# A change to a kernel

A Trainium2 kernel in raw Bass. Each change is traced through the code before it is run; then its result is given, and at the end why.

## The inputs

From the reference program:

~~~python
D_MODEL = 1024
BATCH = 1
SEQ = 256
DEPTH = 2
N_A_LAYERS = DEPTH // 2
N_B_LAYERS = DEPTH - N_A_LAYERS
A_HEADS = 8
A_HEAD_DIM = 128
A_WIDTH = A_HEADS * A_HEAD_DIM
A_CONV = 4
A_CHUNK = 64
B_HEADS = 16
B_GROUPS = 2
B_HPG = B_HEADS // B_GROUPS
B_HEAD_DIM = 64
B_WIDTH = B_HEADS * B_HEAD_DIM
N_BRANCH = 3
L_CMP = 32
CMP_STRIDE = 16
CMP_HIDDEN = 256
L_SLC = 64
N_SEL = 16
WINDOW = 512
Q_BLOCK = 64
NUM_BUCKETS = 32
MAX_DISTANCE = 128
EPS = 1e-6
NEG_INF = -1e30
SEL_BOOST = 1e9
CHUNK = 64
N_MIXERS = 2
N_SB_LAYERS = (DEPTH + 1) // 2
N_RG_LAYERS = DEPTH // 2
SB_HEADS = 16
SB_HEAD_DIM = D_MODEL // SB_HEADS
Q_BLOCK_2 = 128
RG_WIDTH = D_MODEL
RG_BLOCKS = 16
RG_BLOCK_DIM = RG_WIDTH // RG_BLOCKS
RG_CONV = 4
RG_C = 8.0
D_FF = 4 * D_MODEL
_drawn_inputs = setup_inputs
def setup_inputs(seed=0):
    out = dict(first_inputs(seed))
    for name, value in second_inputs(seed + 1).items():
        if name != "x":
            out[name + "_2"] = value
    return out
def setup_inputs(seed=0):
    import zlib
    import numpy as np
    out = dict(_drawn_inputs(seed))
    spreads = {}
    factors = {'rel_bias': 4.528,
     'ada_b': 2.994,
     'norm_g': 6.985,
     'a_onorm_g': 8.0,
     'kv_norm_g': 8.0,
     'cmp_pos_k': 8.0,
     'cmp_pos_v': 8.0,
     'cmp_k_w1': 4.197,
     'cmp_k_w2': 4.169,
     'norm_mix_2': 5.027,
     'norm_mlp_2': 3.659,
     'rg_conv_b_2': 5.342,
     'rg_b_a_2': 64.0,
     'rg_b_x_2': 49.05,
     'norm_final_2': 7.561}
    for name, (base, spread) in spreads.items():
        noise = np.random.default_rng([zlib.crc32(name.encode()), seed]).standard_normal(out[name].shape)
        drawn = base * np.exp(spread * noise) if base else spread * noise
        out[name] = __import__('jax').numpy.asarray(drawn.astype(out[name].dtype))
    for name, factor in factors.items():
        out[name] = (out[name] * factor).astype(out[name].dtype)
    return out
~~~

## The kernel

This version passes the check below. Parts that the changes do not touch are left out, as marked.

~~~python
from contextlib import ExitStack
import numpy as np
import concourse.bass as bass
from concourse import mybir
F32 = mybir.dt.float32
F32R = mybir.dt.float32r
BF16 = mybir.dt.bfloat16
ALU = mybir.AluOpType
ACT = mybir.ActivationFunctionType
AX = mybir.AxisListType.X
P = 128
T = 256
MT = T // P
D = 1024
KC = D // P
# ... lines 16 to 21 left out
BH, BG, HD = 16, 2, 64
# ... lines 23 to 25 left out
NCMP = (T - L_CMP) // CMP_STRIDE + 1
CMP_HID = 256
DFF = 4 * D
FFG = 512
NFFG = DFF // FFG
# ... lines 31 to 86 left out
        src = w.rearrange("(c p) n -> p c n", p=P)[:, k0:k0 + nk, cols]
        out.append((kind, name, src, nk, src.shape[2]))
    def ada(layer, n):
        for half in range(2):
            rows(f"ada{layer}", I["ada_w"][layer], slice(n * 512, (n + 1) * 512), 4 * half, 4, "ada")
    def token_major(name, w, cols):
        for half in range(2):
# ... lines 94 to 111 left out
        for half in range(2):
# ... lines 113 to 134 left out
        down = I["mlp_w2_2"][layer].rearrange("(c p) n -> p c n", p=P)
# ... lines 136 to 153 left out
    def mark(self, ins):
        ins.then_inc(self.sem, 1)
        self.n += 1
    def settle(self):
        self.eng.wait_ge(self.sem, self.n)
    def link(self, ins):
        self.mark(ins)
        self.settle()
def build(nc, I, O, stop=99):
# ... lines 163 to 167 left out
    first_mm, last_mm = {}, {}
    for m, b in enumerate(mm_raw):
        first_mm.setdefault(blocks[b][1], m)
        last_mm[blocks[b][1]] = m
    with ExitStack() as ctx:
        def sb(name, shape, dt=F32, where=ctx):
            return where.enter_context(nc.sbuf_tensor("sb_" + name, shape, dt))
# ... lines 175 to 181 left out
        S = Semaphores()
        G = [ctx.enter_context(nc.psum_tensor(f"G{i}", [P, 512], F32)) for i in range(4)]
        TB = [ctx.enter_context(nc.psum_tensor(f"T{i}", [P, 512], F32)) for i in range(2)]
        X = [ctx.enter_context(nc.psum_tensor(f"X{i}", [P, 512], F32)) for i in range(2)]
# ... lines 186 to 189 left out
        w_lo = [sb(f"w_lo{i}", [P, BLK], F32R) for i in range(SPLIT_SLOTS)]
        hT_hi = sb("hT_hi", [P, KC, T], F32R)
        hT_lo = sb("hT_lo", [P, KC, T], F32R)
# ... lines 193 to 199 stand in the diff
        def const(name):
            at, n = CONST[name]
# ... lines 202 to 205 left out
        ident, ones, cum = const("ident"), const("ones"), const("cum")
        one_col, eps_col = ones[:, 0:1], const("eps")
        with ExitStack() as first:
            def fsb(name, shape, dt=F32):
                return sb(name, shape, dt, first)
            gate_bc = [fsb(f"gate_bc{i}", [P, D]) for i in range(2)]
            final_bc = fsb("final_bc", [P, D])
# ... lines 213 to 215 left out
            mod_scale = [fsb(f"mod_scale{i}", [P, KC]) for i in range(2)]
            mod_shift = [fsb(f"mod_shift{i}", [P, KC]) for i in range(2)]
# ... lines 218 to 317 left out
        kd = xpad[0][:, :, :].rearrange("p c t -> p (c t)")[:, 0:512].rearrange("p (h n) -> p h n", h=4)
        vT = xn[:, :, :].rearrange("p m d -> p (m d)").rearrange("p (h t) -> p h t", h=AH)
# ... lines 320 to 326 stand in the diff
        def four(ap):
            return ap.unsqueeze(1).to_broadcast([P, 4, P])
        def quad(bank):
# ... lines 330 to 348 left out
        def _(pool):
# ... lines 350 to 368 left out
            for i, w in enumerate(("rg_w_a_2", "rg_w_x_2")):
                src = I[w][0].rearrange("(c two) i j -> two i c j", two=2)
# ... lines 371 to 374 left out
        def _(act):
            ch = Chain(act, S["act_own"])
            n = {"fm": 0, "tm": 0}
            def split_hi(m):
# ... lines 379 to 382 left out
                if m >= SPLIT_SLOTS:
                    act.wait_ge(S["w_used"], m - SPLIT_SLOTS + 1)
                s = m % SPLIT_SLOTS
                nk, w = blocks[b][3:5]
                nc.scalar.activation(w_hi[s][:, 0:nk * w], raw[b % RAW_SLOTS][:, 0:nk * w], ACT.Copy).then_inc(S["w_hi"], 1)
            def log_exp_tables():
                act.preload_act_table_set("natural_log_exp_and_others")
            def norm_stats(r):
# ... lines 391 to 421 stand in the diff
            act.wait_ge(S["consts_in"], 16)
            norm_stats(0)
            for g in range(8):
                act.wait_ge(S["toep_done"], g + 1)
                nc.scalar.activation(toep[:, :, g * 32:(g + 1) * 32],
                                     G[g % 4][:, :].rearrange("p (j h) -> p h j", h=BH), ACT.Copy).then_inc(S["toep_out"], 1)
            act.wait_ge(S["toep_done"], 9)
            nc.scalar.activation(bias_cmp[:, :, :, :].rearrange("p q h n -> p q n h"),
                                 TB[0][:, 0:MT * NCMP * BH].rearrange("p (q n h) -> p q n h", q=MT, h=BH),
# ... lines 431 to 437 stand in the diff
            ch.link(nc.scalar.activation(bal[:, :, :], bal[:, :, :], ACT.Exp))
            nc.scalar.activation(bal[:, :, :], bal[:, :, :], ACT.Ln, bias=one_col).then_inc(S["ba_ln"], 1)
            nc.scalar.activation(expA[:, :], param("A_log"), ACT.Exp).then_inc(S["ba_ln"], 1)
            act.wait_ge(S["ba_sp"], 1)
            nc.scalar.activation(beta[:, :, :], basp[:, :, 0:8], ACT.Exp, scale=-1.0).then_inc(S["beta"], 1)
            def conv_silu(f):
                act.wait_ge(S["conv"], f + 1)
                dst = (qT, kT, vT)[f // 4]
# ... lines 446 to 482 left out
            for hg in range(2):
# ... lines 484 to 487 left out
                for m in range(MT):
                    act.wait_ge(S["d1T"], 2 * hg + m + 1)
                    nc.scalar.activation(dd[m][:, :, :], quad(X[m]), ACT.Copy).then_inc(S["d1"], 1)
                act.wait_ge(S["u0"], hg + 1)
                nc.scalar.activation(uu[:, :, :], quad(G[0]), ACT.Copy).then_inc(S["u0_sb"], 1)
                act.wait_ge(S["s1"], hg + 1)
                nc.scalar.activation(s1[:, :, :], quad(G[2]), ACT.Copy).then_inc(S["s1_sb"], 1)
                act.wait_ge(S["v1"], hg + 1)
                nc.scalar.activation(vn[:, :, :], quad(TB[0]), ACT.Copy).then_inc(S["v1_sb"], 1)
            act.wait_ge(S["o_sq"], 1)
            ch.link(nc.scalar.activation(onn[:, :], onn[:, :], ACT.Ln, scale=1.0 / 128, bias=eps_col))
            nc.scalar.activation(onn[:, :], onn[:, :], ACT.Exp, scale=-0.5).then_inc(S["o_rstd"], 1)
            if stop <= 1:
                return
# ... lines 502 to 510 stand in the diff
            act.wait_ge(S["w_used"], m0 + 1)
            for i in range(2):
                for g in range(BG):
                    src = X[0][g * HD:(g + 1) * HD, i * T:(i + 1) * T]
# ... lines 515 to 520 left out
            for br in range(2):
                act.wait_ge(S["w_used"], m0 + 2 + br)
                bank = X[(f0 + 1 + br) % 2]
# ... lines 524 to 546 left out
            for half in range(2):
                ins = nc.scalar.activation(kc_T[half * HD:(half + 1) * HD, :, :],
                                           TB[0][0:HD, 0:BG * NCMP].rearrange("p (g n) -> p g n", g=BG), ACT.Copy)
                ins.then_inc(S["cmp_k"], 1)
# ... lines 551 to 557 stand in the diff
                                 G[0][:, 0:96].rearrange("p (m n) -> p m n", m=MT), ACT.Tanh, scale=0.5)\
# ... lines 559 to 561 left out
            for f in range(4):
                m = first_mm["b_q"] + f
                act.wait_ge(S["w_used"], m + 1)
                nc.scalar.activation(qB[:, 2 * f:2 * f + 2, :], X[(f0 + f) % 2][:, :].rearrange("p (c t) -> p c t", c=2),
                                     ACT.Copy, scale=HD ** -0.5).then_inc(S["fm_out"], 1)
# ... lines 567 to 582 left out
            for h in range(BH + 1):
                if h < BH:
                    act.wait_ge(S["nmx"], h + 1)
                    for br in range(2):
                        for q in range(MT):
                            i = 2 * br + q
                            sl_ = slice(0, P) if q == 0 else slice(P, 3 * P)
                            ins = nc.scalar.activation(pr[h % 2][:, br, sl_], pr[h % 2][:, br, sl_], ACT.Exp,
                                                       bias=nmx[:, h % 2, i:i + 1], accum_out=esum[:, h, br, q:q + 1])
# ... lines 592 to 594 left out
                if h >= 1:
# ... lines 596 to 598 left out
                    nc.scalar.activation(pT[(h - 1) % 2][:, 0, :], TB[0][:, 0:384], ACT.Copy).then_inc(S["pT0"], 1)
# ... lines 600 to 608 stand in the diff
            for f in range(8):
                m = first_mm["sb_qk"] + f
                act.wait_ge(S["w_used"], m + 1)
                dst = (qS if f < 4 else kS)[:, 2 * (f % 4):2 * (f % 4) + 2, :]
                nc.scalar.activation(dst, X[(f0 + f) % 2][:, :].rearrange("p (c t) -> p c t", c=2), ACT.Copy,
                                     scale=HD ** -0.5 if f < 4 else 1.0).then_inc(S["fm_out"], 1)
                split_for(m)
            for b in range(2):
                m = first_mm["sb_v"] + 2 * b
                split_for(m)
                act.wait_ge(S["w_used"], m + 2)
# ... lines 620 to 626 left out
            for h in range(BH + 2):
                if h < BH:
                    act.wait_ge(S["z_min"], h + 1)
                    ch.link(nc.scalar.activation(es[h % 2][:, :, :], es[h % 2][:, :, :], ACT.Exp))
                    nc.scalar.activation(es[h % 2][:, :, :], es[h % 2][:, :, :], ACT.Ln, bias=one_col).then_inc(S["z_ln"], 1)
                if 1 <= h <= BH:
# ... lines 633 to 635 left out
                        act.wait_ge(S["sb_pv"], g - 1)
# ... lines 637 to 648 stand in the diff
                for g in range(NFFG + 1):
                    if g < NFFG:
                        m = mu if g == 0 else mu + 2 + 4 * (g - 1)
                        for n_ in range(2):
                            b = 2 * g + n_
                            act.wait_ge(S["w_used"], m + n_ + 1)
                            if b >= 2:
                                act.wait_ge(S["u_lo"], 2 * NFFG * layer + b - 1)
# ... lines 657 to 660 left out
                            if g >= 2 and n_ == 0:
                                act.wait_ge(S["w_used"], mu + 2 + 4 * (g - 1))
                            nc.scalar.activation(uT_hi[g % 2][:, 2 * n_:2 * n_ + 2, :], ur[b % 2][:, :, :],
                                                 ACT.Square).then_inc(S["u_hi"], 1)
# ... lines 665 to 675 stand in the diff
            transposed_hi("rg", scale=lambda k: param("mix1")[:, k:k + 1], after="down0")
            f0 = 27 + 16
            for f in range(8):
                m = first_mm["rg_in"] + f
                act.wait_ge(S["w_used"], m + 1)
                src = X[(f0 + f) % 2][:, :].rearrange("p (c t) -> p c t", c=2)
                if f < 4:
                    nc.scalar.activation(gT[:, 2 * f:2 * f + 2, :], src, ACT.Gelu_apprx_tanh).then_inc(S["fm_out"], 1)
# ... lines 684 to 688 left out
            for c in range(4):
                act.wait_ge(S["rg_gates"], c + 1)
                for k in (2 * c, 2 * c + 1):
                    for dst, bank, b in ((rr, G[c % 2], "rg_ba"), (ii, G[2 + c % 2], "rg_bx")):
                        ins = nc.scalar.activation(dst[:, k, :], bank[:, (k % 2) * T:(k % 2 + 1) * T], ACT.Sigmoid,
                                                   bias=param(b)[:, k:k + 1])
# ... lines 695 to 709 left out
            for c in range(4):
                sl2 = slice(2 * c, 2 * c + 2)
                act.wait_ge(S["rg_ratio"], c + 1)
                ch.link(nc.scalar.activation(th[:, sl2, :], th[:, sl2, :], ACT.Ln, scale=2.0))
                nc.scalar.activation(th[:, sl2, :], th[:, sl2, :], ACT.Exp, scale=0.5).then_inc(S["rg_mult"], 1)
            for c in range(4):
# ... lines 716 to 722 stand in the diff
            mlp_act(1, 6, 27 + 16 + 8)
            norm_stats(7)
        @block.vector
        def _(dve):
# ... lines 727 to 739 left out
            def ada_sum():
# ... lines 741 to 751 left out
                for c in range(4):
# ... lines 753 to 755 left out
                    else:
                        if c == 0:
                            dve.wait_ge(S["ada_used"], a)
                        ins = nc.vector.scalar_tensor_tensor(acc, w[:, c, :], csil[:, k:k + 1], acc, ALU.mult, ALU.add)
                    if c < 3:
# ... lines 761 to 768 stand in the diff
                dve.wait_ge(S["ada_cols"], layer + 1)
                ch.mark(nc.vector.tensor_tensor(mod_tmp[:, :], X[0][:, 8:16], param(f"ada_scale{layer}"), ALU.add))
                ch.mark(nc.vector.tensor_tensor(mod_shift[layer][:, :], X[0][:, 0:8], param(f"ada_shift{layer}"), ALU.add))
                ch.settle()
                nc.vector.scalar_tensor_tensor(mod_scale[layer][:, :], mod_tmp[:, :], 1.0, param(f"norm_g{layer}"),
                                               ALU.add, ALU.mult).then_inc(S["mod"], 1)
                dve.wait_ge(S["mod"], layer + 1)
            def transposed_lo(call, scale=None):
                for g in range(4):
                    j = 4 * TR[call] + g
# ... lines 779 to 815 stand in the diff
            third = [slice(i * BUCKETS, (i + 1) * BUCKETS) for i in range(3)]
            ch.link(nc.vector.tensor_copy(rb_part[:, 0, :], rb32[:, :]))
            ch.link(nc.vector.tensor_tensor(rb_left[:, 0, :], rb32[:, :], rb_part[:, 0, :], ALU.subtract))
# ... lines 819 to 953 left out
            for m in range(MT):
                nc.vector.tensor_tensor(xn[:, m, :], xn[:, m, :], zs[:, m, :], ALU.mult).then_inc(S["xn_ready"], 1)
# ... lines 956 to 959 left out
            def gate_row(layer):
                dve.wait_ge(S["gate_rows"], layer + 1)
                for i in range(2):
                    nc.vector.tensor_tensor(gate_bc[layer][:, i * 512:(i + 1) * 512], X[i][:, :],
# ... lines 964 to 997 stand in the diff
                for g in range(BG):
                    base = tok2[i][:, g, :]
                    for c in range(0, 16, 8):
                        src = base[:, 2 * c:2 * c + 16 * NCMP].rearrange("p (n x) -> p x n", x=16)[:, 0:16:2, :]
                        dst = win[i][:, c:c + 8, g, :]
# ... lines 1003 to 1111 left out
            for q in range(MT):
                nc.vector.tensor_tensor(xn[:, q, :], xn[:, q, :], sz[:, q, 2, :], ALU.add).then_inc(S["xn_ready"], 1)
# ... lines 1114 to 1131 stand in the diff
                split_for(first_mm["sb_qk"] + f)
            for b in range(4):
# ... lines 1134 to 1144 left out
            def sb_out(g):
                dve.wait_ge(S["sb_pv"], 4 * g + 4)
                for q in range(MT):
                    src = X[g % 2][:, :].rearrange("p (h q d) -> p q h d", h=4, q=MT)[:, q]
                    dst = xn[:, q, g * T:(g + 1) * T].rearrange("p (h d) -> p h d", h=4)
                    ins = nc.vector.tensor_copy(dst, src)
                    ins.then_inc(S["xn_ready"] if g == 3 else S["sb_out"], 1)
            z_first(0)
            for h in range(BH):
                if h + 1 < BH:
                    z_first(h + 1)
                z_second(h)
                if h >= 5 and h % 4 == 1:
# ... lines 1158 to 1173 stand in the diff
                    if g < NFFG:
                        m = mu if g == 0 else mu + 2 + 4 * (g - 1)
                        for n_ in range(2):
# ... lines 1177 to 1183 left out
                            nc.vector.tensor_tensor(uT_lo[g % 2][:, 2 * n_:2 * n_ + 2, :], usq[b % 2][:, :, :],
                                                    uT_hi[g % 2][:, 2 * n_:2 * n_ + 2, :].bitcast(F32), ALU.subtract)\
                                .then_inc(S["u_lo"], 1)
# ... lines 1187 to 1201 stand in the diff
            for i in range(2):
                nc.vector.memset(xp2[i][:, :, 0:CONV - 1], 0.0).then_inc(S["xp2_zero"], 1)
# ... lines 1204 to 1207 left out
            dve.wait_ge(S["lam_ln"], 1)
            ch.link(nc.vector.tensor_tensor(sl[:, :], nsl8[:, :], sl8[:, :], ALU.max))
# ... lines 1210 to 1215 stand in the diff
            for f in range(8):
                split_for(first_mm["rg_in"] + f)
# ... lines 1218 to 1220 left out
                for k in range(CONV):
                    for c in range(2):
                        kc = 2 * (f - 4) + c
                        acc = xc[:, kc, :]
                        src = xp2[f % 2][:, c, k:k + T]
# ... lines 1226 to 1253 left out
            for c in range(4):
                sl2 = slice(2 * c, 2 * c + 2)
# ... lines 1256 to 1272 stand in the diff
        def _(pe):
            n = {"fm": 0, "tm": 0, "mm": 0}
            dt32 = nc.tensor.matmul
            def transpose(out, x, one):
                return dt32(out, x, one, start=True, stop=True)
# ... lines 1278 to 1286 left out
                s, b = m % SPLIT_SLOTS, mm_raw[m]
                return m, slot_view(w_hi[s], b), slot_view(w_lo[s], b)
# ... lines 1289 to 1321 stand in the diff
                if g >= 4:
                    pe.wait_ge(S["toep_out"], g - 3)
# ... lines 1324 to 1337 left out
                ins.then_inc(S["ada_cols"], 1)
            pe.wait_ge(S["consts_in"], 16)
# ... lines 1340 to 1349 stand in the diff
            for f in range(12):
                if f >= 2:
                    pe.wait_ge(S["fm_out"], f - 1)
                feature_block(X[f % 2])
                if f == 0:
# ... lines 1355 to 1357 left out
                    dt32(TB[1][:, 16:24], ones, gdec[:, 0, :], start=True, stop=True).then_inc(S["gc_done"], 1)
# ... lines 1359 to 1452 left out
            def gate_rows(used):
                pe.wait_ge(S["ada_used"], used)
                for i in range(2):
                    ins = dt32(X[i][:, :], ones, ada_acc[:, 2 * D + i * 512:2 * D + (i + 1) * 512], start=True, stop=True)
# ... lines 1457 to 1470 stand in the diff
                    pe.wait_ge(S["fm_out"], 13)
                _, hi, lo = take()
                for k in range(KC):
                    passes(bank[:, 0:T], (hi[:, k, 0:P], lo[:, k, 0:P]), hT(k), k == 0, k == KC - 1)
                for m in range(MT):
                    for k in range(KC):
# ... lines 1477 to 1483 stand in the diff
                    _, hi, lo = take()
# ... lines 1485 to 1490 left out
                    ins.then_inc(S["w_used"], 1)
# ... lines 1492 to 1507 left out
            ada_columns(1, 20)
# ... lines 1509 to 1518 stand in the diff
                if f >= 2:
# ... lines 1520 to 1595 left out
            head_out(BH - 1)
# ... lines 1597 to 1611 stand in the diff
            pe.wait_ge(S["tm_out"], 10)
            def z_scores(h):
# ... lines 1614 to 1616 left out
                bank = G[h % 4]
# ... lines 1618 to 1623 left out
            def z_sums(h):
                pe.wait_ge(S["z_sp"], h + 1)
                bank, sp_ = G[h % 4], es[h % 2]
# ... lines 1627 to 1630 left out
            def sb_pv(h):
# ... lines 1632 to 1634 left out
                bank, w = X[(h // 4) % 2], ws[h % 2]
# ... lines 1636 to 1639 left out
                dt32(bank[:, o + HD:o + P], w[:, 2, :], vS[:, 1, vs_], start=False, stop=True).then_inc(S["sb_pv"], 1)
# ... lines 1641 to 1643 left out
            for h in range(BH):
# ... lines 1645 to 1647 left out
                if h >= 1:
# ... lines 1649 to 1662 stand in the diff
                        for n_ in range(2):
# ... lines 1664 to 1694 stand in the diff
                if c >= 2:
# ... lines 1696 to 1740 left out
    ins = {k: nc.dram_tensor(f"in_{k}", v.shape, mybir.dt.from_np(v.dtype), kind="ExternalInput").ap()
           for k, v in arrays.items()}
# ... lines 1743 to 1746 left out
~~~

## The check

Each version is built for the chip and then run in the instruction-level simulator with its race detector on. The run must end, and the outputs must be finite and agree with the reference within bounds. A version can fail by a data race, a semaphore race, a deadlock, NaN or inf, wrong values, a read of memory that it has not written, or a refusal by the build. The simulator fills memory that was never written with NaN and refuses most reads of bytes that still belong to an earlier tile.

## Change 1, to the kernel above

~~~diff
--- before.py
+++ after.py
@@ -193,7 +193,8 @@
         sb_mask = sb("sb_mask", [P, 3 * P], BF16)
         xres = sb("xres", [P, MT, D])
         xn = sb("xn", [P, MT, D])
-        ss = sb("ss", [P, MT])
+        ss = sb("ss", [P, 2, MT])
+        ss_half = sb("ss_half", [P, MT])
         lnss = sb("lnss", [P, MT])
         rstd = sb("rstd", [P, MT])
         tpair = [sb(f"tpair{i}", [P, 2, T]) for i in range(2)]
@@ -320,7 +321,11 @@
         block = ctx.enter_context(nc.Block())
         TR = {"h0": 0, "y0": 1, "kv": 2, "h1": 3, "y1": 4, "sb": 5, "o2": 6, "m0": 7, "rg": 8, "m1": 9}
         XN = {"h0": 2, "y0": 4, "kv": 6, "h1": 6, "y1": 8, "sb": 10, "o2": 12, "m0": 14, "rg": 16, "m1": 18}
-        XR = {1: 2, 2: 4, 3: 5, 4: 7, 5: 8, 6: 10, 7: 11}
+        XR = {r: 4 * r for r in range(1, 8)}
+        HALVES_FIRST = [(0, 0), (1, 0), (0, 1), (1, 1)]
+        TILES_FIRST = [(0, 0), (0, 1), (1, 0), (1, 1)]
+        def transposed_bank(call, g):
+            return (TB + (X if call in ("y0", "y1", "o2") else G[2:4]))[g]
         def slot_view(t, b):
             _, _, _, nk, n = blocks[b]
             return t[:, 0:nk * n].rearrange("p (c n) -> p c n", c=nk)
@@ -391,31 +396,39 @@
                 log_exp_tables()
                 if r == 0:
                     act.wait_ge(S["x_in"], 16)
-                else:
-                    act.wait_ge(S["x_ready"], XR[r])
-                for m in range(MT):
-                    ch.mark(nc.scalar.activation(xn[:, m, :], xres[:, m, :], ACT.Square, accum_out=ss[:, m:m + 1]))
-                ch.settle()
-                ch.link(nc.scalar.activation(lnss[:, :], ss[:, :], ACT.Ln, scale=1.0 / D, bias=eps_col))
-                nc.scalar.activation(rstd[:, :], lnss[:, :], ACT.Exp, scale=-0.5).then_inc(S["rstd"], 1)
-            def transposed_hi(call, scale=None, shifted=False, after=None):
+                for i, (m, half) in enumerate(HALVES_FIRST if r in (1, 2, 4, 6) else TILES_FIRST):
+                    if r > 0:
+                        act.wait_ge(S["x_ready"], XR[r] - 3 + i)
+                    cs = slice(half * 512, (half + 1) * 512)
+                    ch.link(nc.scalar.activation(xn[:, m, cs], xres[:, m, cs], ACT.Square, accum_out=ss[:, half, m:m + 1]))
+                    if half == 0:
+                        ch.mark(nc.scalar.activation(ss_half[:, m:m + 1], ss[:, 0, m:m + 1], ACT.Identity, scale=1.0 / D,
+                                                     bias=eps_col))
+                    else:
+                        ch.link(nc.scalar.activation(lnss[:, m:m + 1], ss[:, 1, m:m + 1], ACT.Ln, scale=1.0 / D,
+                                                     bias=ss_half[:, m:m + 1]))
+                        nc.scalar.activation(rstd[:, m:m + 1], lnss[:, m:m + 1], ACT.Exp, scale=-0.5).then_inc(S["rstd"], 1)
+            def transposed_hi(call, scale=None, shifted=None, after=None):
                 if after is not None:
                     act.wait_ge(S["w_used"], last_mm[after] + 1)
+                if shifted is not None:
+                    act.wait_ge(S["mod"], shifted + 1)
                 for g in range(4):
-                    j = 4 * TR[call] + g
-                    dst = hT_hi[:, 2 * g:2 * g + 2, :]
-                    if shifted:
-                        act.wait_ge(S["t_shifted"], 4 * (0 if call == "h0" else 1) + g + 1)
-                        ins = nc.scalar.activation(dst, tpair[g % 2][:, :, :], ACT.Copy)
+                    bank = transposed_bank(call, g)
+                    act.wait_ge(S["tr_done"], 4 * TR[call] + g + 1)
+                    if scale is None and shifted is None:
+                        ins = nc.scalar.activation(hT_hi[:, 2 * g:2 * g + 2, :], bank[:, :].rearrange("p (c t) -> p c t", c=2),
+                                                   ACT.Copy)
                     else:
-                        act.wait_ge(S["tr_done"], j + 1)
-                        if scale is None:
-                            ins = nc.scalar.activation(dst, TB[j % 2][:, :].rearrange("p (c t) -> p c t", c=2), ACT.Copy)
-                        else:
-                            for c in range(2):
-                                k = 2 * g + c
-                                ins = nc.scalar.activation(hT_hi[:, k, :], TB[j % 2][:, c * T:(c + 1) * T], ACT.Copy,
-                                                           scale=scale(k))
+                        for c in range(2):
+                            k = 2 * g + c
+                            src = bank[:, c * T:(c + 1) * T]
+                            if shifted is None:
+                                ins = nc.scalar.activation(hT_hi[:, k, :], src, ACT.Copy, scale=scale(k))
+                            else:
+                                ins = nc.scalar.activation(hT_hi[:, k, :], src, ACT.Identity,
+                                                           scale=mod_scale[shifted][:, k:k + 1],
+                                                           bias=mod_shift[shifted][:, k:k + 1])
                     ins.then_inc(S["hT_hi"], 1)
             act.wait_ge(S["params_in"], 16)
             nc.scalar.activation(csil[:, :], param("c"), ACT.Silu).then_inc(S["csil"], 1)
@@ -431,7 +444,7 @@
                                  ACT.Copy).then_inc(S["toep_out"], 1)
             split_hi(0)
             split_hi(1)
-            transposed_hi("h0", shifted=True)
+            transposed_hi("h0", shifted=0)
             split_hi(2)
             log_exp_tables()
             act.wait_ge(S["ba_min"], 1)
@@ -502,9 +515,10 @@
             transposed_hi("y0", scale=lambda k: param("onorm"), after="a_z")
             def split_for(m):
                 split_hi(m + 2)
-            for m in range(first_mm["a_out"], last_mm["a_out"] + 1):
+            for m in range(first_mm["a_out"], last_mm["a_out"]):
                 split_for(m)
             norm_stats(1)
+            split_for(last_mm["a_out"])
             transposed_hi("kv", scale=lambda k: param("kv_g")[:, k:k + 1], after="a_out")
             m0 = first_mm["kv"]
             f0 = 12
@@ -551,7 +565,7 @@
             act.wait_ge(S["cmp_kv"], 2)
             nc.scalar.activation(vc[:, :, :], TB[1][0:NCMP, 0:BG * HD].rearrange("p (g d) -> p g d", g=BG),
                                  ACT.Copy).then_inc(S["cmp_v"], 1)
-            transposed_hi("h1", shifted=True, after="kv")
+            transposed_hi("h1", shifted=1, after="kv")
             m = first_mm["b_gate"]
             act.wait_ge(S["w_used"], m + 1)
             nc.scalar.activation(gsig[:, :, :, :].rearrange("p m b h -> p m (b h)"),
@@ -600,9 +614,10 @@
             if stop <= 2:
                 return
             transposed_hi("y1", after="b_z")
-            for m in range(first_mm["b_out"], last_mm["b_out"] + 1):
+            for m in range(first_mm["b_out"], last_mm["b_out"]):
                 split_for(m)
             norm_stats(2)
+            split_for(last_mm["b_out"])
             norm_stats(3)
             transposed_hi("sb", scale=lambda k: param("mix0")[:, k:k + 1], after="b_out")
             f0 = 19
@@ -637,12 +652,13 @@
                     nc.scalar.activation(ws[g % 2][:, :, :], G[g % 4][:, 0:384].rearrange("p (c n) -> p c n", c=3),
                                          ACT.Exp).then_inc(S["w_exp"], 1)
             transposed_hi("o2", after="sb_v")
-            for m in range(first_mm["sb_o"], last_mm["sb_o"] + 1):
+            for m in range(first_mm["sb_o"], last_mm["sb_o"]):
                 split_for(m)
             if stop <= 3:
                 return
             def mlp_act(layer, norm, f0):
                 norm_stats(norm)
+                split_for(last_mm[("sb_o", "rg_o")[layer]])
                 transposed_hi(f"m{layer}", scale=lambda k: param(f"mlp{layer}")[:, k:k + 1],
                               after=("sb_o", "rg_o")[layer])
                 mu = first_mm[f"up{layer}"]
@@ -665,11 +681,13 @@
                     if g >= 1:
                         m = mu + 4 * g if g < NFFG else mu + 4 * NFFG - 2
                         split_for(m)
-                        split_for(m + 1)
+                        if g < NFFG:
+                            split_for(m + 1)
             mlp_act(0, 4, 27)
             if stop <= 4:
                 return
             norm_stats(5)
+            split_for(last_mm["down0"])
             act.wait_ge(S["lam_min"], 1)
             ch.link(nc.scalar.activation(sl8[:, :], sl[:, :], ACT.Exp))
             nc.scalar.activation(sl8[:, :], sl8[:, :], ACT.Ln, bias=one_col).then_inc(S["lam_ln"], 1)
@@ -716,7 +734,7 @@
                 sl2 = slice(2 * c, 2 * c + 2)
                 act.wait_ge(S["rg_y"], c + 1)
                 nc.scalar.activation(hT_hi[:, sl2, :], xc[:, sl2, :], ACT.Copy).then_inc(S["rg_hi"], 1)
-            for m in range(first_mm["rg_o"], last_mm["rg_o"] + 1):
+            for m in range(first_mm["rg_o"], last_mm["rg_o"]):
                 split_for(m)
             if stop <= 5:
                 return
@@ -761,8 +779,8 @@
                         ch.link(ins)
                 ins.then_inc(S["ada_used"], 1)
             def norm_apply(r):
-                dve.wait_ge(S["rstd"], r + 1)
                 for m in range(MT):
+                    dve.wait_ge(S["rstd"], MT * r + m + 1)
                     nc.vector.tensor_scalar(xn[:, m, :], xres[:, m, :], rstd[:, m:m + 1], None, ALU.mult)\
                         .then_inc(S["xn_ready"], 1)
             def modulation(layer):
@@ -779,37 +797,27 @@
                     dve.wait_ge(S["hT_hi"], j + 1)
                     if scale is None:
                         ins = nc.vector.tensor_tensor(hT_lo[:, 2 * g:2 * g + 2, :],
-                                                      TB[j % 2][:, :].rearrange("p (c t) -> p c t", c=2),
+                                                      transposed_bank(call, g)[:, :].rearrange("p (c t) -> p c t", c=2),
                                                       hT_hi[:, 2 * g:2 * g + 2, :].bitcast(F32), ALU.subtract)
                     else:
                         for c in range(2):
                             k = 2 * g + c
-                            ins = nc.vector.scalar_tensor_tensor(hT_lo[:, k, :], TB[j % 2][:, c * T:(c + 1) * T],
+                            ins = nc.vector.scalar_tensor_tensor(hT_lo[:, k, :], transposed_bank(call, g)[:, c * T:(c + 1) * T],
                                                                  scale(k), hT_hi[:, k, :].bitcast(F32),
                                                                  ALU.mult, ALU.subtract)
                     ins.then_inc(S["hT_lo"], 1)
             def shifted_lo(call, layer):
-                first = 4 * (0 if call == "h0" else 1)
-                def lo(g):
+                for g in range(4):
                     dve.wait_ge(S["hT_hi"], 4 * TR[call] + g + 1)
+                    for c in range(2):
+                        k = 2 * g + c
+                        ch.mark(nc.vector.tensor_scalar(tpair[g % 2][:, c, :], transposed_bank(call, g)[:, c * T:(c + 1) * T],
+                                                        mod_scale[layer][:, k:k + 1], mod_shift[layer][:, k:k + 1],
+                                                        ALU.mult, ALU.add))
+                    ch.settle()
                     nc.vector.tensor_tensor(hT_lo[:, 2 * g:2 * g + 2, :], tpair[g % 2][:, :, :],
                                             hT_hi[:, 2 * g:2 * g + 2, :].bitcast(F32), ALU.subtract)\
                         .then_inc(S["hT_lo"], 1)
-                for g in range(4):
-                    j = 4 * TR[call] + g
-                    dve.wait_ge(S["tr_done"], j + 1)
-                    for c in range(2):
-                        k = 2 * g + c
-                        ins = nc.vector.tensor_scalar(tpair[g % 2][:, c, :], TB[j % 2][:, c * T:(c + 1) * T],
-                                                      mod_scale[layer][:, k:k + 1], mod_shift[layer][:, k:k + 1],
-                                                      ALU.mult, ALU.add)
-                        if c == 0:
-                            ch.mark(ins)
-                        else:
-                            ins.then_inc(S["t_shifted"], 1)
-                    if g >= 1:
-                        lo(g - 1)
-                lo(3)
             for i in range(2):
                 nc.vector.memset(xpad[i][:, :, 0:CONV - 1], 0.0).then_inc(S["xpad_zero"], 1)
             dve.wait_ge(S["rb_in"], 48)
@@ -964,34 +972,32 @@
                                             gate_bc[layer][:, i * 512:(i + 1) * 512], ALU.add).then_inc(S["gate_sb"], 1)
             def split_for(m):
                 split_lo(m + 2)
-            def residual(n, m_last, pair, gate=None):
-                dve.wait_ge(S["w_used"], m_last + 1)
+            def residual(n, stage, pair, gate=None):
                 cs = slice(n * 512, (n + 1) * 512)
-                if gate is None:
-                    for m in range(MT):
-                        ins = nc.vector.tensor_tensor(xres[:, m, cs], xres[:, m, cs], G[2 * (pair % 2) + m][:, :], ALU.add)
-                        if m == 0:
-                            ch.mark(ins)
-                    ins.then_inc(S["x_ready"], 1)
-                    return
                 for m in range(MT):
-                    ch.mark(nc.vector.tensor_tensor(xn[:, m, cs], G[2 * (pair % 2) + m][:, :], gate[:, cs], ALU.mult))
-                ch.settle()
-                for m in range(MT):
-                    ins = nc.vector.tensor_tensor(xres[:, m, cs], xres[:, m, cs], xn[:, m, cs], ALU.add)
                     if m == 0:
-                        ch.mark(ins)
-                ins.then_inc(S["x_ready"], 1)
+                        dve.wait_ge(S["tile0"], pair + 1)
+                    else:
+                        dve.wait_ge(S["w_used"], first_mm[stage] + 2 * n + 2)
+                    added = G[2 * (pair % 2) + m][:, :]
+                    if gate is not None:
+                        ch.link(nc.vector.tensor_tensor(xn[:, m, cs], added, gate[:, cs], ALU.mult))
+                        added = xn[:, m, cs]
+                    nc.vector.tensor_tensor(xres[:, m, cs], xres[:, m, cs], added, ALU.add).then_inc(S["x_ready"], 1)
+            def project(stage, pair, gate=None):
+                m = first_mm[stage]
+                split_for(m)
+                split_for(m + 1)
+                residual(0, stage, pair, gate)
+                split_for(m + 2)
+                residual(1, stage, pair + 1, gate)
             gate_row(0)
             dve.wait_ge(S["gate_sb"], 2)
             transposed_lo("y0", scale=lambda k: param("onorm"))
-            for n_ in range(2):
-                m = first_mm["a_out"] + 2 * n_
-                split_for(m)
-                split_for(m + 1)
-                residual(n_, m + 1, 2 + n_, gate_bc[0])
+            project("a_out", 2, gate_bc[0])
             norm_apply(1)
             transposed_lo("kv", scale=lambda k: param("kv_g")[:, k:k + 1])
+            split_for(last_mm["a_out"])
             m0 = first_mm["kv"]
             dve.wait_ge(S["fm_out"], 13)
             for i, w in enumerate(("pos_k", "pos_v")):
@@ -1114,18 +1120,14 @@
             if stop <= 2:
                 return
             transposed_lo("y1")
-            for n_ in range(2):
-                m = first_mm["b_out"] + 2 * n_
-                split_for(m)
-                split_for(m + 1)
-                residual(n_, m + 1, 10 + n_, gate_bc[1])
-            dve.wait_ge(S["rstd"], 3)
+            project("b_out", 10, gate_bc[1])
             for m in range(MT):
-                ins = nc.vector.scalar_tensor_tensor(xres[:, m, :], xres[:, m, :], rstd[:, m:m + 1], final_bc[:, :],
-                                                     ALU.mult, ALU.mult)
-                if m == 0:
-                    ch.mark(ins)
-            ins.then_inc(S["x_ready"], 1)
+                dve.wait_ge(S["rstd"], 2 * MT + m + 1)
+                for half in range(2):
+                    cs = slice(half * 512, (half + 1) * 512)
+                    nc.vector.scalar_tensor_tensor(xres[:, m, cs], xres[:, m, cs], rstd[:, m:m + 1], final_bc[:, cs],
+                                                   ALU.mult, ALU.mult).then_inc(S["x_ready"], 1)
+            split_for(last_mm["b_out"])
             norm_apply(3)
             transposed_lo("sb", scale=lambda k: param("mix0")[:, k:k + 1])
             for f in range(8):
@@ -1158,16 +1160,13 @@
                     sb_out((h - 5) // 4)
             sb_out(3)
             transposed_lo("o2")
-            for n_ in range(2):
-                m = first_mm["sb_o"] + 2 * n_
-                split_for(m)
-                split_for(m + 1)
-                residual(n_, m + 1, 14 + n_)
+            project("sb_o", 14)
             if stop <= 3:
                 return
             def mlp_dve(layer, norm):
                 norm_apply(norm)
                 transposed_lo(f"m{layer}", scale=lambda k: param(f"mlp{layer}")[:, k:k + 1])
+                split_for(last_mm[("sb_o", "rg_o")[layer]])
                 f0 = 27 + 24 * layer
                 mu = first_mm[f"up{layer}"]
                 for g in range(NFFG + 1):
@@ -1187,15 +1186,17 @@
                     if g >= 1:
                         m = mu + 4 * g if g < NFFG else mu + 4 * NFFG - 2
                         split_for(m)
-                        split_for(m + 1)
-                dve.wait_ge(S["w_used"], last_mm[f"down{layer}"] + 1)
+                        if g < NFFG:
+                            split_for(m + 1)
                 for m in range(MT):
+                    if m == 0:
+                        dve.wait_ge(S["mlp_tile0"], layer + 1)
+                    else:
+                        dve.wait_ge(S["w_used"], last_mm[f"down{layer}"] + 1)
                     for n_ in range(2):
                         cs = slice(n_ * 512, (n_ + 1) * 512)
-                        ins = nc.vector.tensor_tensor(xres[:, m, cs], xres[:, m, cs], G[2 * m + n_][:, :], ALU.add)
-                        if (m, n_) != (1, 1):
-                            ch.mark(ins)
-                ins.then_inc(S["x_ready"], 1)
+                        nc.vector.tensor_tensor(xres[:, m, cs], xres[:, m, cs], G[2 * m + n_][:, :], ALU.add)\
+                            .then_inc(S["x_ready"], 1)
             mlp_dve(0, 4)
             if stop <= 4:
                 return
@@ -1210,6 +1211,7 @@
             nc.vector.tensor_scalar(sl8[:, :], sl[:, :], 8.0, None, ALU.mult).then_inc(S["lam8"], 1)
             nc.vector.tensor_scalar(nsl8[:, :], sl[:, :], -8.0, None, ALU.mult).then_inc(S["lam8"], 1)
             transposed_lo("rg", scale=lambda k: param("mix1")[:, k:k + 1])
+            split_for(last_mm["down0"])
             dve.wait_ge(S["xp2_zero"], 2)
             wconv = param("rg_conv").rearrange("p (k c) -> p k c", k=CONV)
             f0 = 27 + 16
@@ -1256,17 +1258,13 @@
                 dve.wait_ge(S["rg_hi"], c + 1)
                 nc.vector.tensor_tensor(hT_lo[:, sl2, :], xc[:, sl2, :], hT_hi[:, sl2, :].bitcast(F32), ALU.subtract)\
                     .then_inc(S["rg_lo"], 1)
-            for n_ in range(2):
-                m = first_mm["rg_o"] + 2 * n_
-                split_for(m)
-                split_for(m + 1)
-                residual(n_, m + 1, 16 + n_)
+            project("rg_o", 16)
             if stop <= 5:
                 return
             mlp_dve(1, 6)
-            dve.wait_ge(S["rstd"], 8)
             dve.wait_ge(S["nf_in"], 16)
             for m in range(MT):
+                dve.wait_ge(S["rstd"], 7 * MT + m + 1)
                 nc.vector.scalar_tensor_tensor(xn[:, m, :], xres[:, m, :], rstd[:, m:m + 1], nf_bc[:, :], ALU.mult, ALU.mult)\
                     .then_inc(S["out_ready"], 1)
         @block.tensor
@@ -1289,33 +1287,40 @@
             def hT(k, m=None):
                 sl = slice(0, T) if m is None else slice(m * P, (m + 1) * P)
                 return hT_hi[:, k, sl], hT_lo[:, k, sl]
-            def feature_block(bank, chunks=2):
+            def fresh(call, k):
+                if call is not None and k % 2 == 0:
+                    pe.wait_ge(S["hT_lo"], 4 * TR[call] + k // 2 + 1)
+            def feature_block(bank, call=None):
                 _, hi, lo = take()
-                for c in range(chunks):
+                for c in range(2):
                     for k in range(KC):
+                        if c == 0:
+                            fresh(call, k)
                         cs = slice(c * P, (c + 1) * P)
                         ins = passes(bank[:, c * T:(c + 1) * T], (hi[:, k, cs], lo[:, k, cs]), hT(k), k == 0, k == KC - 1)
                 ins.then_inc(S["w_used"], 1)
-            def token_blocks(banks):
+            def token_blocks(banks, call=None):
                 for half in range(2):
                     _, hi, lo = take()
                     for m in range(MT):
                         for c in range(4):
                             k = 4 * half + c
+                            if m == 0:
+                                fresh(call, k)
                             ins = passes(banks[m][:, :], hT(k, m), (hi[:, c, :], lo[:, c, :]), k == 0, k == KC - 1)
+                        if (half, m) == (1, 0):
+                            ins.then_inc(S["tile0"], 1)
                     ins.then_inc(S["w_used"], 1)
             def transposes(call):
-                pe.wait_ge(S["xn_ready"], XN[call])
-                for g in range(4):
-                    j = 4 * TR[call] + g
-                    if j >= 2:
-                        pe.wait_ge(S["hT_lo"], j - 1)
-                    for c in range(2):
-                        for m in range(MT):
+                for m in range(MT):
+                    pe.wait_ge(S["xn_ready"], XN[call] - 1 + m)
+                    for g in range(4):
+                        bank = transposed_bank(call, g)
+                        for c in range(2):
                             k = 2 * g + c
-                            ins = transpose(TB[j % 2][:, c * T + m * P:c * T + (m + 1) * P],
-                                                      xn[:, m, k * P:(k + 1) * P], ident)
-                    ins.then_inc(S["tr_done"], 1)
+                            ins = transpose(bank[:, c * T + m * P:c * T + (m + 1) * P], xn[:, m, k * P:(k + 1) * P], ident)
+                        if m == MT - 1:
+                            ins.then_inc(S["tr_done"], 1)
             pe.wait_ge(S["hot_in"], 32)
             pe.wait_ge(S["rbx"], 3)
             for g in range(8):
@@ -1340,10 +1345,11 @@
             ada_columns(0, 8)
             pe.wait_ge(S["toep_out"], 9)
             transposes("h0")
-            pe.wait_ge(S["hT_lo"], 4)
             _, hi, lo = take()
             for m in range(MT):
                 for k in range(KC):
+                    if m == 0:
+                        fresh("h0", k)
                     ins = passes(G[0][:, m * 16:(m + 1) * 16], hT(k, m), (hi[:, k, :], lo[:, k, :]), k == 0, k == KC - 1)
             ins.then_inc(S["w_used"], 1)
             pe.wait_ge(S["mod"], 1)
@@ -1457,14 +1463,12 @@
                 ins.then_inc(S["gate_rows"], 1)
             pe.wait_ge(S["o1_sb"], 2)
             gate_rows(12)
+            pe.wait_ge(S["gate_sb"], 2)
             transposes("y0")
-            pe.wait_ge(S["hT_lo"], 4 * (TR["y0"] + 1))
             for b in range(2):
-                token_blocks(G[2 * b:2 * b + 2])
+                token_blocks(G[2 * b:2 * b + 2], "y0" if b == 0 else None)
             transposes("kv")
-            pe.wait_ge(S["hT_lo"], 4 * (TR["kv"] + 1))
-            pe.wait_ge(S["gate_sb"], 2)
-            feature_block(X[0])
+            feature_block(X[0], "kv")
             for br in range(2):
                 bank = X[(1 + br) % 2]
                 if br == 1:
@@ -1477,7 +1481,7 @@
                         ins = passes(bank[:, T + m * P:T + (m + 1) * P], hT(k, m), (hi[:, k, P:T], lo[:, k, P:T]),
                                      k == 0, k == KC - 1)
                 ins.then_inc(S["w_used"], 1)
-            pe.wait_ge(S["x_ready"], 2)
+            pe.wait_ge(S["x_ready"], XR[1])
             for i in range(2):
                 pe.wait_ge(S["win_lo"], i + 1)
                 for half in range(2):
@@ -1509,10 +1513,11 @@
             pe.wait_ge(S["cmp_k"], 2)
             pe.wait_ge(S["vbd"], 2)
             transposes("h1")
-            pe.wait_ge(S["hT_lo"], 4 * (TR["h1"] + 1))
             _, hi, lo = take()
             for m in range(MT):
                 for k in range(KC):
+                    if m == 0:
+                        fresh("h1", k)
                     ins = passes(G[0][:, m * 48:(m + 1) * 48], hT(k, m), (hi[:, k, :], lo[:, k, :]), k == 0, k == KC - 1)
             ins.then_inc(S["w_used"], 1)
             for f in range(4):
@@ -1597,15 +1602,13 @@
             if stop <= 2:
                 return
             transposes("y1")
-            pe.wait_ge(S["hT_lo"], 4 * (TR["y1"] + 1))
             for b in range(2):
-                token_blocks(G[2 * b:2 * b + 2])
+                token_blocks(G[2 * b:2 * b + 2], "y1" if b == 0 else None)
             transposes("sb")
-            pe.wait_ge(S["hT_lo"], 4 * (TR["sb"] + 1))
             for f in range(8):
                 if f >= 2:
                     pe.wait_ge(S["fm_out"], 19 + f - 1)
-                feature_block(X[(19 + f) % 2])
+                feature_block(X[(19 + f) % 2], "sb" if f == 0 else None)
             for b in range(2):
                 token_blocks(G[2 * b:2 * b + 2])
             pe.wait_ge(S["fm_out"], 27)
@@ -1649,14 +1652,12 @@
                     sb_pv(h - 1)
             sb_pv(BH - 1)
             transposes("o2")
-            pe.wait_ge(S["hT_lo"], 4 * (TR["o2"] + 1))
             for b in range(2):
-                token_blocks(G[2 * b:2 * b + 2])
+                token_blocks(G[2 * b:2 * b + 2], "o2" if b == 0 else None)
             if stop <= 3:
                 return
             def mlp_pe(layer):
                 transposes(f"m{layer}")
-                pe.wait_ge(S["hT_lo"], 4 * (TR[f"m{layer}"] + 1))
                 f0 = 27 + 24 * layer
                 for g in range(NFFG + 1):
                     if g < NFFG:
@@ -1664,31 +1665,32 @@
                             b = f0 + 2 * g + n_
                             if 2 * g + n_ >= 2:
                                 pe.wait_ge(S["fm_out"], b - 1)
-                            feature_block(X[b % 2])
+                            feature_block(X[b % 2], f"m{layer}" if 2 * g + n_ == 0 else None)
                     if g >= 1:
                         q = g - 1
                         for n_ in range(2):
                             _, hi, lo = take()
                             pe.wait_ge(S["u_lo"], 2 * NFFG * layer + 2 * q + n_ + 1)
-                            for c in range(2):
-                                k = 2 * n_ + c
-                                for m in range(MT):
-                                    ms = slice(m * P, (m + 1) * P)
+                            for m in range(MT):
+                                ms = slice(m * P, (m + 1) * P)
+                                for c in range(2):
+                                    k = 2 * n_ + c
                                     for o in range(2):
                                         ins = passes(G[2 * m + o][:, :], (uT_hi[q % 2][:, k, ms], uT_lo[q % 2][:, k, ms]),
                                                      (hi[:, c, o * 512:(o + 1) * 512], lo[:, c, o * 512:(o + 1) * 512]),
                                                      q == 0 and k == 0, q == NFFG - 1 and k == 3)
+                                if q == NFFG - 1 and (n_, m) == (1, 0):
+                                    ins.then_inc(S["mlp_tile0"], 1)
                             ins.then_inc(S["w_used"], 1)
             mlp_pe(0)
             if stop <= 4:
                 return
             transposes("rg")
-            pe.wait_ge(S["hT_lo"], 4 * (TR["rg"] + 1))
             for f in range(8):
                 b = 27 + 16 + f
                 if f >= 2:
                     pe.wait_ge(S["fm_out"], b - 1)
-                feature_block(X[b % 2])
+                feature_block(X[b % 2], "rg" if f == 0 else None)
             pe.wait_ge(S["wbd_in"], 64)
             for c in range(4):
                 pe.wait_ge(S["rg_conv"], c + 1)
~~~

### Trace

**Step 1. The hunks in order.**
- `ss` becomes `[P, 2, MT]`; `ss_half` is added.
- `XR[r] = 4 * r`; two visiting orders; `transposed_bank` gives TB0, TB1, then X0, X1 (y0, y1, o2) or G2, G3 (the rest).
- `norm_stats` works per half tile, and `rstd` counts per tile.
- `transposed_hi` reads the new banks, and applies scale and bias itself for h0/h1; `t_shifted` disappears.
- ACT defers the last `split_for` of several stages.
- `norm_apply` waits per tile; `transposed_lo`/`shifted_lo` read the new banks.
- `residual`/`project` use `tile0` and per-tile `x_ready`. Final scaling is split into halves.
- `mlp_dve` uses `mlp_tile0`; DVE splits are deferred.
- PE gains `fresh`, `tile0`, `mlp_tile0` and tile-first `transposes` without `hT_lo` waits. A `gate_sb` wait moves ahead of y0, and a `gate_sb` and several `hT_lo` waits go.

**Step 2. x_ready counts.** Each `project` gives 4 increments: n=0 m=0,1, then n=1 m=0,1. Final scaling gives 4 and each MLP 4. Totals are 4, 8, 12, 16, 20, 24, 28, which equal `XR[1..7]`. For r=1, i=0..3 waits 1..4, visiting (0,0),(1,0),(0,1),(1,1), the residual's order. For r=3, 5, 7 the producers go tile by tile, as `TILES_FIRST` does. Counts and bytes correspond.

**Step 3. norm_stats dataflow.** Does Ln read `ss_half` too early? The Identity is only marked, but the next `ch.link` on a Square settles everything marked, and that precedes the Ln. `rstd[:, m]` is reused at r=3: ACT writes tile 0 after `x_ready` 10, which follows both DVE halves that read it. `lnss` reuse is ordered through `rstd` and `x_ready` in the same way. In the gated residual, `xn[:, m, cs]` is read by the add that increments `x_ready`; only then does Square overwrite it. These bytes are ordered.

**Step 4. rstd counts.** Norm r posts 2r+1 and 2r+2. `norm_apply` waits `MT * r + m + 1`; final scaling waits 5 and 6; the output waits 15 and 16. At r=1, DVE may write `xn[:, 0, :]` after 3 while ACT squares tile 1 half 1, which is disjoint.

**Step 5. tile0 counts.** `residual` waits `pair + 1`. The passing `tm_out` wait of 10 after sb_v equals 14 token pairs through pair 13 minus the four residual pairs 2, 3, 10, 11, so pair numbers match calls. Tile 1 waits `first_mm[stage] + 2 * n + 2`, equal to the old `m_last + 1`.

**Step 6. Deferred splits: a cycle?** For a_out, splits up to `last - 1` prepare blocks through `last + 1`, which is kv's first. PE needs that one for `feature_block(X[0], "kv")`; kv's second block is split after norm 1 on ACT and after `transposed_lo("kv")` on DVE, whose inputs need no later block. The MLP tail leaves `mu + 31` out and the next stage issues it for layer 0. After down1 no later product is printed. No cycle appears in printed lines; the `split_hi` guard lines are left out.

**Step 7. New operands for h0/h1.** ACT reads PSUM with `mod_scale`/`mod_shift` columns as `[P, 1]` operands, which is legal. It waits `mod` first, and `mod_shift` is settled before the `mod` increment. The Trainium skill's "ScalarE: Activation LUTs" lists identity among the fillers present in every table set. DVE recomputes the value into `tpair`, settles, and subtracts hi, so a small rounding difference lands in lo.

**Step 8. Banks G2, G3 in transposes.** For kv, `xn_ready` 5 follows both residuals, which read G2/G3, in DVE order. sb, m0, rg and m1 have the same shape. For m0 the down product first writes G2/G3 after the first feature block, where `fresh` has waited for all four `hT_lo` groups. For h0, `toep_out` 9 covers the ACT reads of G2, G3 and TB0. h1's prior G readers are mostly in omitted lines.

**Step 9. Banks X0, X1 for y0.** `gate_rows` fills X0/X1 and DVE reads both, posting `gate_sb` twice. `pe.wait_ge(S["gate_sb"], 2)` now stands before `transposes("y0")`, which orders these reads before the writes. DVE reaches `gate_row(0)` without needing y0's transposes, so it does not block. y1's last X readers are in omitted lines.

**Step 10. Banks X0, X1 for o2.** Who last reads X1? `sb_out(3)` has `src = X[g % 2][...]`, so X1, in two copies:
- q=0 reads columns h*128+0..63 and, since g == 3, raises `xn_ready` from 10 to 11.
- q=1 reads columns h*128+64..127 and raises it to 12.

PE runs `sb_pv(BH - 1)`, then `transposes("o2")`. At m=0 it executes `pe.wait_ge(S["xn_ready"], XN[call] - 1 + m)` = 12 - 1 + 0 = 11. It then writes TB0, TB1, X0 and, at g=3, `bank = X[1]`, columns 0..127 (k=6) and 256..383 (k=7). The wait for 12 comes only at m=1.

Does any line close it? `transposes` has no other wait inside, the old `hT_lo` waits are removed, and no wait stands between `sb_pv(BH - 1)` and the call. At count 11 the q=1 copy need not have finished, nor even started. PE can overwrite columns 64..127 and 320..383, exactly bytes that q=1 reads.

Six transposes precede the first X1 write, which gives only time, not order. The Trainium skill's "PSUM — Partial Sum Buffer" states that a TensorE write and a VectorE read of one bank and quadrant at once are a collision, and asks for a semaphore guard per bank. The old version used TB banks and waited for 12, so this overlap is new.

**Step 11. Other PE places.** `token_blocks` with `fresh` waits groups 1, 2 in half 0 and 3, 4 in half 1 before tile 0 uses them. In the down product each bank starts at q=0, k=0 and ends at k=3 still; `mlp_tile0` is on the last write to G0/G1, while tile 1 goes to G2/G3. Both hold.

**Step 12. Weighing.** Counts, splits and operand rules trace clean where printed. The remaining fault is the unordered pair in step 10: the PE transpose into X1 against the DVE q=1 copy from X1 in `sb_out(3)`. A detector that judges by ordering should report it even where the six earlier transposes hide it in time. The forecast is a data race at the o2 transposes.

Verdict before the run: it fails with a data race (chance of passing: 10 in 100).

### Result

The version failed with a data race.

~~~text
PsumBankConflict: PSUM bank conflict (core 0): PE WRITE(X1) and the earlier DVE READ(X1) both use PSUM bank 7, partitions 0-31, and nothing orders them: the earlier instruction is DVE instruction #756 and engine PE is only synchronized with DVE instructions through #755.
Prior Instruction I-3130 : DVE TensorCopy out=[dt.float32@sb_xn_set+1792:[[2048, 128], [1, 256]]] in=[dt.float32@X1_set+64:[[512, 128], [128, 4], [1, 64]]]  update:S[xn_ready]++1
Current Instruction I-7678 :  PE Matmult out=[dt.float32@X1_set:[[512, 128], [1, 128]]] in=[dt.float32@sb_consts_set:[[1801, 128], [1, 128]], dt.float32@sb_xn_set+768:[[2048, 128], [1, 128]]] start_tensor_calc=True stop_tensor_calc=True tile_size=(128, 128) tile_position=(0, 0) 
~~~

## Trying a fix

Step 10 found this. Prior I-3130, DVE #756, is the q=1 copy of sb_out(3) from X1 at offset 64; I-7678 is the k=6, m=0 transpose. The wait for 11 covers only #755. X1's first write must follow xn_ready 12; guarding it alone keeps earlier overlap.

~~~diff
--- before.py
+++ after.py
@@ -1317,4 +1317,6 @@
                     for g in range(4):
                         bank = transposed_bank(call, g)
+                        if (call, m, g) == ("o2", 0, 3):
+                            pe.wait_ge(S["xn_ready"], XN[call])
                         for c in range(2):
                             k = 2 * g + c
~~~

The added wait for 12 puts the q=1 copy before the first transpose into X1. DVE reaches that copy from sb_pv alone, so no cycle arises, and no count changes. TB0, TB1 and X0 have no reader in sb_out(3). The risk is a later fault that this one hid, for example bank reuse at m0 or rg, where some readers stand in left-out lines. Chance of passing: 80 in 100.

The patched version passed the check.

The pass confirms that no unordered access to X1 is left at o2 and that the other banks and counts hold in the simulator; the patched version was not run on a chip. The patch cures the fault. It gives up only the early start of the k=6 and k=7 transposes of token tile 0.

## Why change 1 failed

The rule is a semaphore guard per bank and quadrant, as the Trainium skill's PSUM page asks. The earlier kernel was protected by transposing into the TB banks alone and by waiting for 12 before the first transpose.

A chip is exposed too (not run): a PE write with a VectorE read of one bank and quadrant at once raises `PSUM_COLLISION`. Six earlier transposes may hide it in time but do not order it.

The trace in hindsight. Step 10 decided it, and its column ranges and its six earlier transposes recount correctly. The `x_ready` totals 4 to 28 in step 2, the `rstd` waits in step 4 and the ten `tm_out` pairs in step 5 also hold.

Step 1 counts one `gate_sb` wait twice: the wait that goes is the one that moves ahead of y0. On step 6's remark about `split_hi`: its `act.wait_ge(S["w_used"], m - SPLIT_SLOTS + 1)` is printed, while the value of `SPLIT_SLOTS`, four other lines of `split_hi` and the body of `split_lo` are not. Step 8 is wrong that both residuals before kv read G2 and G3: by `G[2 * (pair % 2) + m]`, pair 2 reads G0 and G1 and only pair 3 reads G2 and G3; the order it draws from `xn_ready` 5 still holds. Step 6 rested partly on those left-out lines, step 8 on omitted G readers for h1, and step 9 left y1's last X readers open. The patched version keeps all three as the change wrote them, so its pass supports the deferred splits, h1's use of G2 and G3, and y1's use of X0 and X1.

To carry over. When a transpose starts per tile on a lower semaphore count and also moves to new PSUM banks, list the last reader of each new bank and check that the lower count, or another wait before the first write to that bank, covers it. That the count covers the tile's source data is not enough.
